# A change to a kernel

A Trainium2 kernel in Tile. Each change is traced through the code before it is run; then its result is given, and at the end why.

## The inputs

From the reference program:

~~~python
D_MODEL = 1024
BATCH = 1
SEQ = 512
DEPTH = 2
N_MIXERS = 4
D_FF = 2816
NORM_EPS = 1e-6
N_SUBLAYERS = 3
N_ADA = 3 * N_SUBLAYERS
POOL_WINDOWS = (2, 4, 8, 16)
POOL_GROUP = D_MODEL // len(POOL_WINDOWS)
POOL_MAX_W = max(POOL_WINDOWS)
FOX_HEADS = 16
FOX_HEAD_DIM = D_MODEL // FOX_HEADS
FOX_BLOCK = 128
S5_GROUP = 16
S5_GROUPS = D_MODEL // S5_GROUP
S5_STATE = 64
S5_DT_MIN = 1e-3
S5_DT_MAX = 1e-1
CONV_WIDTH = 3
LAYERS_PER_MIXER = tuple(len(range(m, DEPTH, N_MIXERS)) for m in range(N_MIXERS))
HEAD_DIM = 64
A_HEADS = 8
B_HEADS = 4
DILATED_CONFIGS = ((128, 1), (512, 4), (2048, 16))
MAX_WINDOW = 2048
Q_BLOCK = 128
A_WIDTH = A_HEADS * HEAD_DIM
B_QK_WIDTH = B_HEADS * 2 * HEAD_DIM
B_V_WIDTH = B_HEADS * 2 * HEAD_DIM
ATTN_IN = 3 * A_WIDTH + 2 * B_QK_WIDTH + B_V_WIDTH
ATTN_OUT = A_WIDTH + B_V_WIDTH
ATTN_SPLITS = (A_WIDTH, 2 * A_WIDTH, 3 * A_WIDTH, 3 * A_WIDTH + B_QK_WIDTH, 3 * A_WIDTH + 2 * B_QK_WIDTH)
LRU_WIDTH = D_MODEL
LRU_BLOCKS = 8
def setup_inputs(seed=0):
    out = dict(first_inputs(seed))
    for name, value in second_inputs(seed + 1).items():
        if name != "x":
            out[name + "_2"] = value
    return out
def setup_inputs(seed=0):
    import zlib
    import numpy as np
    out = dict(_drawn_inputs(seed))
    spreads = {}
    factors = {'norm_g': 3.893,
     'pool_scale': 3.228,
     'fox_q_gain': 8.0,
     'fox_k_gain': 8.0,
     'attn_norm_2': 3.626,
     'a_q_norm_2': 32.708,
     'a_k_norm_2': 40.372,
     'b_q_norm_2': 7.292,
     'b_k_norm_2': 7.352,
     'b_sub_norm_2': 157.857,
     'b_lam_q1_2': 32.448,
     'b_lam_k1_2': 200.0,
     'rec_norm_2': 20.439,
     'rec_conv_b_2': 13.783,
     'rec_gate_a_b_2': 58.646,
     'rec_gate_x_b_2': 57.278,
     'ffn_norm_2': 18.45,
     'ffn_conv_b_2': 31.924}
    for name, (base, spread) in spreads.items():
        noise = np.random.default_rng([zlib.crc32(name.encode()), seed]).standard_normal(out[name].shape)
        drawn = base * np.exp(spread * noise) if base else spread * noise
        out[name] = __import__('jax').numpy.asarray(drawn.astype(out[name].dtype))
    for name, factor in factors.items():
        out[name] = (out[name] * factor).astype(out[name].dtype)
    return out
~~~

## The kernel

This version passes the check below. Parts that the changes do not touch are left out, as marked.

~~~python
import math
import numpy as np
import concourse.bass as bass
from concourse import mybir
F32 = mybir.dt.float32
F32R = mybir.dt.float32r
I32 = mybir.dt.int32
AF = mybir.ActivationFunctionType
ALU = mybir.AluOpType
AX = mybir.AxisListType
P = 128
S = 512
NT = S // P
D = 1024
KD = D // P
EPS = 1e-6
NEG = -1e30
DFF = 2816
FDIM = 3072
CH = 8
NCHUNK = 501
FULL = [(0, S)]
HALVES = [(0, 256), (256, 512)]
VECS = [("ada_b", 144), ("norm_g", 48), ("pool_scale", 8), ("attn_norm_2", 8), ("rec_norm_2", 8),
# ... lines 25 to 28 left out
VOFF = {}
# ... lines 30 to 33 left out
NV = _o
def f32(ap):
    return ap.bitcast(F32)
class Net:
    def __init__(self, tc, ins, out, pools):
        self.tc, self.nc, self.i, self.out = tc, tc.nc, ins, out
        self.con, self.wp, self.act, self.sm, self.ps, self.dr = pools
        self.order = []
        self.cur = None
        self.ada_q = []
        self.n = 0
    def name(self, s):
        self.n += 1
        return f"{s}_{self.n}"
    def slot(self, dt=F32, w=512, s="a"):
        return self.act.tile([P, w], dt, tag="act", name=self.name(s))
    def small(self, w, s="s"):
        return self.sm.tile([P, w], F32, tag=f"sm{w}", name=self.name(s))
    def bank(self, tag, s="ps"):
        return self.ps.tile([P, 512], F32, tag=tag, name=self.name(s))
    def vec(self, name, k=0, n=1):
        o = VOFF[name] + k
        return self.vecs[:, o:o + n]
    def weight(self, *desc):
        nc = self.nc
        n = len(self.order)
        c, k = divmod(n, CH)
        if k == 0:
            with self.tc.high_priority(offset=PRE):
                raw = self.wp.tile([P, CH * P], F32, tag="raw", name=self.name("raw"), bufs=RAWB)
                h = self.wp.tile([P, CH * P], F32R, tag="wh", name=self.name("wh"), bufs=WB)
                l = self.wp.tile([P, CH * P], F32R, tag="wl", name=self.name("wl"), bufs=WB)
                nc.sync.dma_start(raw, self.i["wstream"][c])
                nc.scalar.activation(h, raw, AF.Copy)
                nc.vector.tensor_tensor(l, raw, f32(h), ALU.subtract)
            self.cur = (h, l)
            if self.ada_q:
                self.ada_tile(*self.ada_q.pop(0))
        self.order.append(desc)
        return self.cur[0][:, k * P:(k + 1) * P], self.cur[1][:, k * P:(k + 1) * P]
    def weight2(self, descs):
        for d in descs:
            self.weight(*d)
        k = (len(self.order) - 1) % CH - 1
        return self.cur[0][:, k * P:(k + 2) * P], self.cur[1][:, k * P:(k + 2) * P]
    def mm3(self, out, w, x, start, stop):
        mm = self.nc.tensor.matmul
        mm(out, w[0], x[0], start=start, stop=False)
        mm(out, w[0], x[1], start=False, stop=False)
        mm(out, w[1], x[0], start=False, stop=stop)
    def split(self, y, h, l, hbias=None):
        self.nc.scalar.activation(h, y, AF.Copy)
        self.nc.vector.tensor_tensor(l, y, f32(h), ALU.subtract)
    def ada_tile(self, l, s, comp, k):
        nc = self.nc
        col = (l * 9 + s * 3 + comp) * KD + k
        raw = self.wp.tile([P, D], F32, tag="raw", name=self.name("raw"), bufs=RAWB)
        nc.sync.dma_start(raw, self.i["ada_t"][l, ((s * 3 + comp) * KD + k) * P:((s * 3 + comp) * KD + k + 1) * P, :])
        nc.vector.tensor_tensor_reduce(raw, raw, self.cond, 1.0, self.vec("ada_b", col), ALU.mult, ALU.add,
                                       self.mod[:, col:col + 1])
    def ada_need(self, l, s, comps):
        for comp in comps:
            for k in range(KD):
                self.ada_q.append((l, s, comp, k))
    def ada_flush(self):
        while self.ada_q:
            self.ada_tile(*self.ada_q.pop(0))
    def modcols(self, l, s, comp):
        o = (l * 9 + s * 3 + comp) * KD
        return self.mod[:, o:o + KD]
    def adaln_cols(self, l, s):
        a = self.small(KD, "ada_a")
        self.nc.vector.scalar_tensor_tensor(a, self.modcols(l, s, 1), 1.0, self.vec("norm_g", (l * 3 + s) * KD, KD),
                                            ALU.add, ALU.mult)
        return a, self.modcols(l, s, 0)
    def gate_cols(self, l, s, half):
        c = self.small(KD, "coef")
        nc = self.nc
        if half:
            nc.vector.tensor_scalar(c, self.modcols(l, s, 2), 0.5, 0.5, ALU.mult, ALU.add)
        else:
            nc.vector.tensor_scalar(c, self.modcols(l, s, 2), 1.0, None, ALU.add)
        return c
    def rstd(self, ss, w, n):
        nc = self.nc
        v, y, t = self.small(w, "v"), self.small(w, "y"), self.small(w, "t")
        nc.vector.tensor_scalar(v, ss, 1.0 / n, EPS, ALU.mult, ALU.add)
        nc.vector.tensor_scalar(y.bitcast(I32), v.bitcast(I32), -0.5, 1597463007, ALU.mult, ALU.add)
        for _ in range(3):
            nc.vector.tensor_tensor(t, y, y, ALU.mult)
            nc.vector.scalar_tensor_tensor(t, t, -0.5, v, ALU.mult, ALU.mult)
            nc.vector.scalar_tensor_tensor(y, t, 1.5, y, ALU.add, ALU.mult)
        return y
    def square(self, m, t0, t1, late):
        nc = self.nc
        if m == 0:
            if t0 == 0:
                self.acc = self.slot(s="acc")
            nc.scalar.activation(self.acc[:, t0:t1], self.x[:, 0, t0:t1], AF.Square)
            return
        sq = self.slot(s="sq")
        nc.scalar.activation(sq[:, :t1 - t0], self.x[:, m, t0:t1], AF.Square)
        eng = nc.vector if late else nc.gpsimd
        eng.tensor_tensor(self.acc[:, t0:t1], self.acc[:, t0:t1], sq[:, :t1 - t0], ALU.add)
    def norm(self, gain, shift, split=True):
        nc = self.nc
        hs = [self.slot(F32R, s="hn") for _ in range(KD)] if split else None
        ls = [self.slot(F32R, s="ln") for _ in range(KD)] if split else None
        ys = [self.slot(s="yn") for _ in range(KD)]
        for t0, t1 in HALVES:
# ... lines 144 to 153 left out
            for k in range(KD):
# ... lines 155 to 163 left out
                else:
                    nc.scalar.activation(h, y, AF.Identity, bias=shift[:, k:k + 1])
                    nc.vector.scalar_tensor_tensor(l, y, shift[:, k:k + 1], f32(h), ALU.add, ALU.subtract)
        return list(zip(hs, ls)) if split else ys
    def residual(self, m, t0, t1, ps, coef, final, late=False):
        nc = self.nc
        x = self.x[:, m, t0:t1]
        if coef is None:
            nc.vector.tensor_tensor(x, ps[:, t0:t1], x, ALU.add)
        else:
            nc.vector.scalar_tensor_tensor(x, ps[:, t0:t1], coef[:, m:m + 1], x, ALU.mult, ALU.add)
        if final == "norm":
            self.square(m, t0, t1, late)
        elif final == "out":
            nc.sync.dma_start(self.out[m][:, t0:t1], x)
    def project_out(self, xs, desc, coef, final):
        n = len(xs)
        tail = TAIL if final == "norm" else 0
        for m in range(KD - tail):
            ps = self.bank("mm")
            for k in range(n):
                self.mm3(ps, self.weight(*desc(k, m)), xs[k], k == 0, k == n - 1)
            self.residual(m, 0, S, ps, coef, final)
        if tail:
            ws = {m: [self.weight(*desc(k, m)) for k in range(n)] for m in range(KD - tail, KD)}
            pss = {m: self.bank("mm") for m in ws}
            for t0, t1 in HALVES:
                for m in ws:
                    for k in range(n):
                        self.mm3(pss[m][:, t0:t1], ws[m][k], (xs[k][0][:, t0:t1], xs[k][1][:, t0:t1]), k == 0, k == n - 1)
                    self.residual(m, t0, t1, pss[m], coef, final, late=True)
    def project(self, xs, descs, parts):
        pss = [self.bank("mm") for _ in descs]
        n = len(xs)
# ... lines 198 to 212 left out
        hn = self.norm(a, shift)
# ... lines 214 to 230 left out
    def pool(self):
# ... lines 232 to 234 left out
        coef = self.gate_cols(0, 1, False)
        nc.vector.tensor_tensor(coef, coef, self.vec("pool_scale", 0, KD), ALU.mult)
        xs = []
        for k in range(KD):
            w = 2 << (k // 2)
            cur, d = ys[k], 1
            while d < w:
# ... lines 242 to 245 left out
                cur, d = nxt, 2 * d
            nc.vector.tensor_tensor(cur[:, :w - 1], cur[:, :w - 1], self.rcnt[:, :w - 1], ALU.mult)
            nc.vector.tensor_tensor(cur[:, :w - 1], cur[:, :w - 1], ys[k][:, :w - 1], ALU.subtract)
            nc.vector.scalar_tensor_tensor(cur[:, w - 1:], cur[:, w - 1:], 1.0 / w, ys[k][:, w - 1:], ALU.mult, ALU.subtract)
            h, l = self.slot(F32R), self.slot(F32R)
            self.split(cur, h, l)
            xs.append((h, l))
        for m in range(KD):
            g, e = divmod(m, 2)
            ps = self.bank("mm")
            for k in range(2):
                self.mm3(ps, self.weight("pool_w", (0, g), k, e), xs[2 * g + k], k == 0, k == 1)
            self.residual(m, 0, S, ps, coef, "norm")
    def proj_tok(self, hn, desc):
        pss = [self.bank("mm") for _ in range(2)]
        mm = self.nc.tensor.matmul
        for k in range(KD):
            wh, wl = self.weight2(desc(k))
            for i in range(NT):
                o = pss[i // 2][:, (i % 2) * 256:(i % 2) * 256 + 256]
                xh, xl = hn[k][0][:, i * P:(i + 1) * P], hn[k][1][:, i * P:(i + 1) * P]
                mm(o, xh, wh, start=k == 0 and i % 2 == 0, stop=False)
                mm(o, xh, wl, start=False, stop=False)
                mm(o, xl, wh, start=False, stop=k == KD - 1 and i % 2 == 1)
        return pss
    def proj_v(self, hn, desc):
        vs = []
        for i, ps in enumerate(self.proj_tok(hn, desc)):
            v = self.slot(s="v")
            (self.nc.scalar.copy if i else self.nc.vector.tensor_copy)(v, ps)
            vs.append(v)
        return lambda j, c, w: vs[j // 2][:, (j % 2) * 256 + c:(j % 2) * 256 + c + w]
    def proj_qk(self, hn, desc, gq, gk):
        nc = self.nc
        raws = []
        ss = self.small(16, "ss")
        for b, ps in enumerate(self.proj_tok(hn, desc)):
            raw = self.slot(s="qk")
            nc.scalar.copy(raw, ps)
            sq = self.slot(s="sq")
            nc.gpsimd.tensor_tensor(sq, raw, raw, ALU.mult)
            nc.vector.tensor_reduce(ss[:, b * 8:(b + 1) * 8], sq.rearrange("p (h e)->p h e", e=64), AX.X, ALU.add)
            raws.append(raw)
        r = self.rstd(ss, 16, 64)
        for b, raw in enumerate(raws):
            v = raw.rearrange("p (h e)->p h e", e=64)
            nc.vector.tensor_tensor(v, v, r[:, b * 8:(b + 1) * 8].unsqueeze(2).broadcast_to([P, 8, 64]), ALU.mult)
        out = []
        for b, g in ((0, gq), (1, gk)):
            t = self.bank("t")
            for i in range(NT):
                c = (i % 2) * 256 + b * P
                nc.tensor.transpose(t[:, i * P:(i + 1) * P], raws[i // 2][:, c:c + P], self.ident)
            h, l = self.slot(F32R, s="qkh"), self.slot(F32R, s="qkl")
            nc.scalar.activation(h, t, AF.Identity, scale=g)
            nc.vector.scalar_tensor_tensor(l, t, g, f32(h), ALU.mult, ALU.subtract)
            out.append((h, l))
        return out
    def scores(self, qk, j, bias):
        nc = self.nc
        q, k = qk
        o = 64 * j
        nmax, rs = self.small(4, "nmax"), self.small(4, "rs")
        ps = []
        for i in range(NT):
            n = P * (i + 1)
            s = self.bank("s", "score")
            qh, ql = (t[o:o + 64, i * P:(i + 1) * P] for t in q)
            kh, kl = (t[o:o + 64, :n] for t in k)
            nc.tensor.matmul(s[:, :n], qh, kh, start=True, stop=False)
            nc.tensor.matmul(s[:, :n], qh, kl, start=False, stop=False)
            nc.tensor.matmul(s[:, :n], ql, kh, start=False, stop=True)
            p = self.slot(s="p")
            init = 3e38
            for c, b in bias(i):
                w = b.shape[1]
                nc.vector.tensor_tensor_reduce(p[:, c:c + w], s[:, c:c + w], b, -1.0, init, ALU.add, ALU.min,
                                               nmax[:, i:i + 1])
                init = nmax[:, i:i + 1]
            nc.scalar.activation(p[:, :n], p[:, :n], AF.Exp, bias=nmax[:, i:i + 1], scale=-1.0,
                                 accum_out=rs[:, i:i + 1])
            ps.append(p)
        return ps, rs
    def values(self, ps, v, o):
        nc = self.nc
        pts = []
        for j in range(NT):
            t = self.bank("t", "pt")
            for i in range(j, NT):
                nc.tensor.transpose(t[:, (i - j) * P:(i - j + 1) * P], ps[i][:, j * P:(j + 1) * P], self.ident)
            pt = self.slot(s="pt")
            n = (NT - j) * P
            (nc.scalar.copy if j % 2 else nc.vector.tensor_copy)(pt[:, :n], t[:, :n])
            pts.append(pt)
        for i in range(NT):
            for j in range(i + 1):
                nc.tensor.matmul(o(i), pts[j][:, (i - j) * P:(i - j + 1) * P], v(j), start=j == 0, stop=j == i)
    def out_pair(self, ot):
        nc = self.nc
        t = self.bank("t")
        for i in range(NT):
            nc.tensor.transpose(t[:, i * P:(i + 1) * P], ot[:, i * P:(i + 1) * P], self.ident)
        h, l = self.slot(F32R, s="oh"), self.slot(F32R, s="ol")
        nc.scalar.copy(h, t)
        nc.vector.tensor_tensor(l, t, f32(h), ALU.subtract)
        return h, l
    def plain_pair(self, qk, bias2, v):
        nc = self.nc
        o = self.bank("o")
        ov = o.rearrange("p (i h e)->p i h e", i=NT, h=2)
        rc = self.small(8, "rc")
        rcv = rc.rearrange("p (i h)->p i h", h=2)
        for hh in range(2):
            ps, rs = self.scores(qk, hh, bias2[hh])
            nc.vector.reciprocal(rcv[:, :, hh], rs)
            self.values(ps, lambda t, hh=hh: v(t, hh), lambda i, hh=hh: ov[:, i, hh, :])
        ot = self.slot(s="ot")
        nc.vector.tensor_tensor(ot.rearrange("p (g e)->p g e", e=64), o.rearrange("p (g e)->p g e", e=64),
                                rc.unsqueeze(2).broadcast_to([P, 8, 64]), ALU.mult)
        return ot
    def fox(self):
        nc = self.nc
        a, shift = self.adaln_cols(1, 1)
        hn = self.norm(a, shift)
        gq = self.small(1, "gq")
        nc.vector.tensor_scalar(gq, self.vec("fox_q_gain"), 0.125, None, ALU.mult)
        gk = self.vec("fox_k_gain")
        W = "fox_w_in"
        pf = self.bank("mm")
        for k in range(KD):
            self.mm3(pf, self.weight(W, (0,), k, 24), hn[k], k == 0, k == KD - 1)
        z, e, mn = self.slot(), self.slot(), self.slot()
        nh = 16
        nc.scalar.activation(z[:nh], pf[:nh], AF.Identity, bias=self.vec("fox_b_f")[:nh])
        nc.scalar.activation(e[:nh], z[:nh], AF.Abs)
        nc.scalar.activation(e[:nh], e[:nh], AF.Exp, scale=-1.0)
        nc.scalar.activation(e[:nh], e[:nh], AF.Ln, bias=1.0)
        nc.vector.tensor_scalar(mn[:nh], z[:nh], 0.0, None, ALU.min)
        nc.vector.tensor_tensor(e[:nh], e[:nh], mn[:nh], ALU.subtract)
        cum = self.slot(s="cum")
        nc.vector.tensor_tensor_scan(cum[:nh], self.ones_row[:nh], e[:nh], 0.0, ALU.mult, ALU.add)
        cumd = self.dr.tile([nh, S], F32, tag="cum", name=self.name("cumd"))
        nc.sync.dma_start(cumd, cum[:nh])
        ots = []
        for p in range(8):
            if p % 2 == 0:
                v = self.proj_v(hn, lambda k: [(W, (0,), k, 16 + p), (W, (0,), k, 17 + p)])
            t = self.proj_qk(hn, lambda k: [(W, (0,), k, p), (W, (0,), k, 8 + p)], gq, gk)
            biases = []
            for hh in range(2):
                head = 2 * p + hh
                b = self.slot(s="fb")
                nc.sync.dma_start(b, cumd[head:head + 1, :].broadcast_to([P, S]))
                bt = self.slot(s="fbt")
                nc.gpsimd.tensor_tensor(bt.rearrange("p (i e)->p i e", i=NT), b.rearrange("p (i e)->p i e", i=NT),
                                        self.tri.unsqueeze(1).broadcast_to([P, NT, P]), ALU.add)
                def bias(i, b=b, bt=bt):
                    d = (i * P, bt[:, i * P:(i + 1) * P])
                    return [(0, b[:, :i * P]), d] if i else [d]
                biases.append(bias)
            c0 = (p % 2) * P
            ots.append(self.plain_pair(t, biases, lambda j, hh, v=v, c0=c0: v(j, c0 + hh * 64, 64)))
        outs = [self.out_pair(ot) for ot in ots]
        coef = self.gate_cols(1, 1, False)
        self.project_out(outs, lambda k, m: ("fox_w_o", (0,), k, m), coef, "norm")
    def toeplitz(self, h):
        b = self.slot(s="tb")
        self.nc.sync.dma_start(b, self.i["toep"][h])
        return lambda i: [(0, b[:, S - P * (i + 1):])]
    def hybrid(self):
        nc = self.nc
        hn = self.norm(self.vec("attn_norm_2", 0, KD), None)
        W = "attn_w_in_2"
        gs = {}
        for n in "ab":
            g = self.small(1, "gq")
            nc.vector.tensor_scalar(g, self.vec(f"{n}_q_norm_2"), 0.125, None, ALU.mult)
            gs[n] = (g, self.vec(f"{n}_k_norm_2"))
        lv = self.lamv
        ls = self.small(4, "lam")
        junk = self.slot()
        for t in range(2):
            nc.vector.tensor_tensor_reduce(junk[:, :64], lv[:, 128 * t:128 * t + 64], lv[:, 128 * t + 64:128 * t + 128],
                                           1.0, 0.0, ALU.mult, ALU.add, ls[:, t:t + 1])
        nc.scalar.activation(ls[:, :2], ls[:, :2], AF.Exp)
        nlam = self.small(1, "nlam")
        lam_init = 0.8 - 0.6 * math.exp(-0.3 * 0)
        nc.vector.tensor_tensor(nlam, ls[:, 1:2], ls[:, 0:1], ALU.subtract)
        nc.vector.tensor_scalar(nlam, nlam, -lam_init, None, ALU.add)
        ots = []
        for p in range(4):
            if p % 2 == 0:
                v = self.proj_v(hn, lambda k: [(W, (0,), k, 8 + p), (W, (0,), k, 9 + p)])
            t = self.proj_qk(hn, lambda k: [(W, (0,), k, p), (W, (0,), k, 4 + p)], *gs["a"])
            biases = [self.toeplitz(2 * p + hh) for hh in range(2)]
            c0 = (p % 2) * P
            ots.append(self.plain_pair(t, biases, lambda j, hh, v=v, c0=c0: v(j, c0 + hh * 64, 64)))
        for h in range(4):
            if h % 2 == 0:
                v = self.proj_v(hn, lambda k: [(W, (0,), k, 20 + h), (W, (0,), k, 21 + h)])
            t = self.proj_qk(hn, lambda k: [(W, (0,), k, 12 + h), (W, (0,), k, 16 + h)], *gs["b"])
            bias = self.toeplitz(8 + h)
            p0, r0 = self.scores(t, 0, bias)
            p1, r1 = self.scores(t, 1, bias)
            mix, rc = self.small(4, "mix"), self.small(4, "rc")
            nc.vector.reciprocal(mix, r1)
            nc.vector.scalar_tensor_tensor(mix, r0, nlam, mix, ALU.mult, ALU.mult)
            nc.vector.reciprocal(rc, r0)
            for i in range(NT):
                n = P * (i + 1)
                nc.vector.scalar_tensor_tensor(p0[i][:, :n], p1[i][:, :n], mix[:, i:i + 1], p0[i][:, :n], ALU.mult, ALU.add)
            o = self.bank("o")
            c0 = (h % 2) * P
            self.values(p0, lambda j, v=v, c0=c0: v(j, c0, P), lambda i: o[:, i * P:(i + 1) * P])
            ot, sq = self.slot(s="ot"), self.slot(s="osq")
            o3, ot3 = (u.rearrange("p (i e)->p i e", i=NT) for u in (o, ot))
            nc.vector.tensor_tensor(ot3, o3, rc.unsqueeze(2).broadcast_to([P, NT, P]), ALU.mult)
            nc.gpsimd.tensor_tensor(sq, ot, ot, ALU.mult)
            ss = self.small(4, "oss")
            nc.vector.tensor_reduce(ss, sq.rearrange("p (i e)->p i e", i=NT), AX.X, ALU.add)
            r = self.rstd(ss, 4, 2 * 64)
            nc.vector.tensor_tensor(ot3, ot3, r.unsqueeze(2).broadcast_to([P, NT, P]), ALU.mult)
            nc.vector.scalar_tensor_tensor(ot3, ot3, 1.0 - lam_init, self.bsub.unsqueeze(1).broadcast_to([P, NT, P]),
                                           ALU.mult, ALU.mult)
            ots.append(ot)
        outs = [self.out_pair(ot) for ot in ots]
        self.project_out(outs, lambda k, m: ("attn_w_out_2", (0,), k, m), None, "norm")
    def conv_into(self, c, ps, wname, w0, stride, width, bias, k):
        nc = self.nc
        tap = lambda t: self.vec(wname, w0 + t * stride + k)
        nc.scalar.activation(c, ps, AF.Identity, bias=bias, scale=tap(width - 1))
        for s in range(1, width):
            nc.vector.scalar_tensor_tensor(c[:, s:], ps[:, :S - s], tap(width - 1 - s), c[:, s:], ALU.mult, ALU.add)
    def conv_ffn(self, l):
        nc = self.nc
        hn = self.norm(self.vec("ffn_norm_2", l * KD, KD), None)
        nj = FDIM // P
        groups = [range(0, 12), range(12, nj)]
# ... lines 484 to 506 left out
        nc.scalar.activation(e, e, AF.Exp, scale=-1.0)
# ... lines 508 to 520 left out
    def recurrent(self):
# ... lines 522 to 524 left out
        hn = self.norm(self.vec("rec_norm_2", 0, KD), None)
        W = "rec_w_in_2"
# ... lines 527 to 551 left out
        aa, last = [], sig
# ... lines 553 to 561 left out
        outs = []
# ... lines 563 to 575 left out
    def load(self):
        nc, i, con = self.nc, self.i, self.con
        self.cond = con.tile([P, D], F32, name="cond")
        nc.sync.dma_start(self.cond, i["c"].broadcast_to([P, D]))
        nc.scalar.activation(self.cond, self.cond, AF.Silu)
        self.x = con.tile([P, KD, S], F32, name="xres")
        for k in range(KD):
            nc.sync.dma_start(self.x[:, k, :], i["xt"][k])
        self.vecs = con.tile([P, NV], F32, name="vecs")
        nc.sync.dma_start(self.vecs, i["vecs"])
        self.ident = con.tile([P, P], F32, name="ident")
        nc.sync.dma_start(self.ident, i["ident"])
        self.tri = con.tile([P, P], F32, name="tri")
        nc.sync.dma_start(self.tri, i["tri"])
        self.rcnt = con.tile([P, 16], F32, name="rcnt")
        nc.sync.dma_start(self.rcnt, i["rcnt"])
        self.lamv = con.tile([P, 256], F32, name="lamv")
        nc.sync.dma_start(self.lamv, i["lamv"].broadcast_to([P, 256]))
        self.bsub = con.tile([P, P], F32, name="bsub")
        nc.sync.dma_start(self.bsub, i["b_sub_norm"].broadcast_to([P, P]))
        self.mod = con.tile([P, 144], F32, name="mod")
        self.ones = con.tile([P, 1], F32, name="ones")
        nc.vector.memset(self.ones, 1.0)
        self.ones_row = con.tile([16, S], F32, name="ones_row")
# ... lines 600 to 627 left out
PRE = 300
MMB = 3
TB = 2
RAWB = 4
WB = 5
ACTB = 58
TAIL = 1
HEAD = 1
def build(tc, ins, out):
    with tc.tile_pool(name="con", bufs=1) as con, \
            tc.tile_pool(name="wp", bufs=4) as wp, \
            tc.tile_pool(name="act", bufs=ACTB) as act, \
            tc.tile_pool(name="sm", bufs=10) as sm, \
            tc.tile_pool(name="dr", bufs=1, space=bass.MemoryType.DRAM) as dr, \
            tc.tile_pool(name="pmm", bufs=MMB, space=bass.MemoryType.PSUM) as pmm, \
            tc.tile_pool(name="paux", bufs=2, space=bass.MemoryType.PSUM) as paux, \
            tc.tile_pool(name="pt", bufs=TB, space=bass.MemoryType.PSUM) as pt, \
            tc.tile_pool(name="po", bufs=1, space=bass.MemoryType.PSUM) as po:
        class Banks:
            def tile(self, shape, dt, tag, name):
                return {"mm": pmm, "s": paux, "t": pt, "o": po}[tag].tile(shape, dt, tag=tag, name=name)
        net = Net(tc, ins, out, (con, wp, act, sm, Banks(), dr))
        net.go()
        assert len(net.order) == NCHUNK * CH, len(net.order)
    return net.order
def cols(v):
    v = np.asarray(v).reshape(-1, P)
    return v.T
# ... lines 656 to 661 left out
    toep = []
# ... lines 663 to 666 left out
    tri = np.where(np.arange(P)[:, None] >= np.arange(P)[None, :], 0.0, NEG)
    rcnt = np.broadcast_to(1.0 / np.arange(1, 17), (P, 16))
    f = lambda a: np.ascontiguousarray(a, dtype=np.float32)
    return dict(toep=f(np.stack(toep)), tri=f(tri), rcnt=f(rcnt), ident=np.eye(P, dtype=np.float32))
SHAPES = dict(wstream=(NCHUNK, P, CH * P), ada_t=(2, 9 * D, D), xt=(KD, P, S), c=(1, D), vecs=(P, NV),
              lamv=(1, 256), b_sub_norm=(1, P), toep=(12, P, S), tri=(P, P), rcnt=(P, 16), ident=(P, P))
def pack(inputs, order):
    a = {k: np.asarray(v) for k, v in inputs.items()}
    f = np.ascontiguousarray
# ... lines 676 to 680 left out
    vec = np.zeros((P, NV), np.float32)
# ... lines 682 to 696 left out
def kernel(**inputs):
# ... lines 698 to 701 left out
    ins = {k: nc.dram_tensor(f"in_{k}_dram", s, F32, kind="ExternalInput").ap() for k, s in SHAPES.items()}
    out = nc.dram_tensor("out_0_dram", (KD, P, S), F32, kind="ExternalOutput").ap()
    with tile.TileContext(nc) as tc:
        order = build(tc, ins, out)
# ... lines 706 to 710 left out
~~~

## The check

Each version is built for the chip and then run in the instruction-level simulator with its race detector on. The run must end, and the outputs must be finite and agree with the reference within bounds. A version can fail by a data race, a semaphore race, a deadlock, NaN or inf, wrong values, a read of memory that it has not written, or a refusal by the build. The simulator fills memory that was never written with NaN and refuses most reads of bytes that still belong to an earlier tile. Tile gives a tile its slot at its first write; tiles of one tag take their slots in the order in which the code first writes them, while other ready work may be reordered; a deadlock over slots is found when the kernel is built. The race detector takes semaphore waits and drains, with what follows from them, as order. Queue order serves between TensorE's matmuls and transposes, except in the row-tile case below; on another engine it does not order a compute instruction's write after an earlier compute instruction's read, whatever the distance. It also counts as data races, when nothing orders them, two engines on one PSUM bank and 32-partition quadrant, reads included; two matmuls from different row tiles of one tiling mode into one bank and quadrant; and two Pool instructions in which different Q7 cores both read or both write the same 16 partitions, the cores being counted from each operand's start partition. A wait on an engine's compute instruction covers its earlier compute instructions. Most reads of SBUF or PSUM bytes last written under another tensor's name are refused, padding included.

## Change 1, to the kernel above

~~~diff
--- before.py
+++ after.py
@@ -47,6 +47,8 @@
         return f"{s}_{self.n}"
     def slot(self, dt=F32, w=512, s="a"):
         return self.act.tile([P, w], dt, tag="act", name=self.name(s))
+    def ahead(self, tag):
+        return self.act.tile([P, S], F32, tag=tag, name=self.name(tag), bufs=FBB)
     def small(self, w, s="s"):
         return self.sm.tile([P, w], F32, tag=f"sm{w}", name=self.name(s))
     def bank(self, tag, s="ps"):
@@ -176,10 +178,10 @@
             self.square(m, t0, t1, late)
         elif final == "out":
             nc.sync.dma_start(self.out[m][:, t0:t1], x)
-    def project_out(self, xs, desc, coef, final):
+    def project_out(self, xs, desc, coef, final, m0=0):
         n = len(xs)
         tail = TAIL if final == "norm" else 0
-        for m in range(KD - tail):
+        for m in range(m0, KD - tail):
             ps = self.bank("mm")
             for k in range(n):
                 self.mm3(ps, self.weight(*desc(k, m)), xs[k], k == 0, k == n - 1)
@@ -256,42 +258,65 @@
             for k in range(2):
                 self.mm3(ps, self.weight("pool_w", (0, g), k, e), xs[2 * g + k], k == 0, k == 1)
             self.residual(m, 0, S, ps, coef, "norm")
-    def proj_tok(self, hn, desc):
-        pss = [self.bank("mm") for _ in range(2)]
+    @staticmethod
+    def weave(main, fill):
+        tm, tf = sum(c for c, _ in main) or 1.0, sum(c for c, _ in fill)
+        dm = df = 0.0
+        k = 0
+        for c, fn in main:
+            fn()
+            dm += c
+            while k < len(fill) and df + 0.5 * fill[k][0] <= tf * dm / tm:
+                df += fill[k][0]
+                fill[k][1]()
+                k += 1
+        for _, fn in fill[k:]:
+            fn()
+    def proj_units(self, hn, desc, done):
+        pss = []
         mm = self.nc.tensor.matmul
-        for k in range(KD):
-            wh, wl = self.weight2(desc(k))
-            for i in range(NT):
-                o = pss[i // 2][:, (i % 2) * 256:(i % 2) * 256 + 256]
+        cur = {}
+        def unit(k, b):
+            if k == 0:
+                pss.append(self.bank("mm"))
+            if b == 0:
+                cur["w"] = self.weight2(desc(k))
+            wh, wl = cur["w"]
+            for i in (2 * b, 2 * b + 1):
+                o = pss[b][:, (i % 2) * 256:(i % 2) * 256 + 256]
                 xh, xl = hn[k][0][:, i * P:(i + 1) * P], hn[k][1][:, i * P:(i + 1) * P]
                 mm(o, xh, wh, start=k == 0 and i % 2 == 0, stop=False)
                 mm(o, xh, wl, start=False, stop=False)
                 mm(o, xl, wh, start=False, stop=k == KD - 1 and i % 2 == 1)
-        return pss
-    def proj_v(self, hn, desc):
-        vs = []
-        for i, ps in enumerate(self.proj_tok(hn, desc)):
-            v = self.slot(s="v")
-            (self.nc.scalar.copy if i else self.nc.vector.tensor_copy)(v, ps)
-            vs.append(v)
-        return lambda j, c, w: vs[j // 2][:, (j % 2) * 256 + c:(j % 2) * 256 + c + w]
-    def proj_qk(self, hn, desc, gq, gk):
+            if k == KD - 1 and b == 1:
+                done(pss)
+        return [(0.65, lambda k=k, b=b: unit(k, b)) for k in range(KD) for b in range(2)]
+    def v_units(self, hn, desc, out):
+        def done(pss):
+            vs = []
+            for i, ps in enumerate(pss):
+                v = self.slot(s="v")
+                (self.nc.scalar.copy if i else self.nc.vector.tensor_copy)(v, ps)
+                vs.append(v)
+            out.append(lambda j, c, w: vs[j // 2][:, (j % 2) * 256 + c:(j % 2) * 256 + c + w])
+        return self.proj_units(hn, desc, done)
+    def qk_units(self, hn, desc, gq, gk, out):
         nc = self.nc
         raws = []
-        ss = self.small(16, "ss")
-        for b, ps in enumerate(self.proj_tok(hn, desc)):
-            raw = self.slot(s="qk")
-            nc.scalar.copy(raw, ps)
-            sq = self.slot(s="sq")
-            nc.gpsimd.tensor_tensor(sq, raw, raw, ALU.mult)
-            nc.vector.tensor_reduce(ss[:, b * 8:(b + 1) * 8], sq.rearrange("p (h e)->p h e", e=64), AX.X, ALU.add)
-            raws.append(raw)
-        r = self.rstd(ss, 16, 64)
-        for b, raw in enumerate(raws):
-            v = raw.rearrange("p (h e)->p h e", e=64)
-            nc.vector.tensor_tensor(v, v, r[:, b * 8:(b + 1) * 8].unsqueeze(2).broadcast_to([P, 8, 64]), ALU.mult)
-        out = []
-        for b, g in ((0, gq), (1, gk)):
+        def done(pss):
+            ss = self.small(16, "ss")
+            for b, ps in enumerate(pss):
+                raw = self.slot(s="qk")
+                nc.scalar.copy(raw, ps)
+                sq = self.slot(s="sq")
+                nc.gpsimd.tensor_tensor(sq, raw, raw, ALU.mult)
+                nc.vector.tensor_reduce(ss[:, b * 8:(b + 1) * 8], sq.rearrange("p (h e)->p h e", e=64), AX.X, ALU.add)
+                raws.append(raw)
+            r = self.rstd(ss, 16, 64)
+            for b, raw in enumerate(raws):
+                v = raw.rearrange("p (h e)->p h e", e=64)
+                nc.vector.tensor_tensor(v, v, r[:, b * 8:(b + 1) * 8].unsqueeze(2).broadcast_to([P, 8, 64]), ALU.mult)
+        def turn(b, g):
             t = self.bank("t")
             for i in range(NT):
                 c = (i % 2) * 256 + b * P
@@ -300,14 +325,16 @@
             nc.scalar.activation(h, t, AF.Identity, scale=g)
             nc.vector.scalar_tensor_tensor(l, t, g, f32(h), ALU.mult, ALU.subtract)
             out.append((h, l))
-        return out
-    def scores(self, qk, j, bias):
-        nc = self.nc
-        q, k = qk
+        return self.proj_units(hn, desc, done), [(0.43, lambda: turn(0, gq)), (0.43, lambda: turn(1, gk))]
+    def score_units(self, qk, j, bias, ps, nrs):
+        nc = self.nc
         o = 64 * j
-        nmax, rs = self.small(4, "nmax"), self.small(4, "rs")
-        ps = []
-        for i in range(NT):
+        def unit(i):
+            q, k = qk
+            if i == 0:
+                nrs.append(self.small(4, "nmax"))
+                nrs.append(self.small(4, "rs"))
+            nmax, rs = nrs
             n = P * (i + 1)
             s = self.bank("s", "score")
             qh, ql = (t[o:o + 64, i * P:(i + 1) * P] for t in q)
@@ -325,11 +352,13 @@
             nc.scalar.activation(p[:, :n], p[:, :n], AF.Exp, bias=nmax[:, i:i + 1], scale=-1.0,
                                  accum_out=rs[:, i:i + 1])
             ps.append(p)
-        return ps, rs
-    def values(self, ps, v, o):
+        return [(0.17 * (i + 1), lambda i=i: unit(i)) for i in range(NT)]
+    def value_units(self, ps, v, o, first, last):
         nc = self.nc
         pts = []
-        for j in range(NT):
+        def turn(j):
+            if j == 0:
+                first()
             t = self.bank("t", "pt")
             for i in range(j, NT):
                 nc.tensor.transpose(t[:, (i - j) * P:(i - j + 1) * P], ps[i][:, j * P:(j + 1) * P], self.ident)
@@ -337,32 +366,116 @@
             n = (NT - j) * P
             (nc.scalar.copy if j % 2 else nc.vector.tensor_copy)(pt[:, :n], t[:, :n])
             pts.append(pt)
-        for i in range(NT):
+        def unit(i):
             for j in range(i + 1):
                 nc.tensor.matmul(o(i), pts[j][:, (i - j) * P:(i - j + 1) * P], v(j), start=j == 0, stop=j == i)
-    def out_pair(self, ot):
-        nc = self.nc
-        t = self.bank("t")
-        for i in range(NT):
-            nc.tensor.transpose(t[:, i * P:(i + 1) * P], ot[:, i * P:(i + 1) * P], self.ident)
-        h, l = self.slot(F32R, s="oh"), self.slot(F32R, s="ol")
-        nc.scalar.copy(h, t)
-        nc.vector.tensor_tensor(l, t, f32(h), ALU.subtract)
-        return h, l
-    def plain_pair(self, qk, bias2, v):
-        nc = self.nc
-        o = self.bank("o")
-        ov = o.rearrange("p (i h e)->p i h e", i=NT, h=2)
-        rc = self.small(8, "rc")
-        rcv = rc.rearrange("p (i h)->p i h", h=2)
+            if i == NT - 1:
+                last()
+        return ([(0.11 * (NT - j), lambda j=j: turn(j)) for j in range(NT)]
+                + [(0.21 * (i + 1), lambda i=i: unit(i)) for i in range(NT)])
+    def out_units(self, ot, outs):
+        def unit():
+            t = self.bank("t")
+            for i in range(NT):
+                self.nc.tensor.transpose(t[:, i * P:(i + 1) * P], ot[:, i * P:(i + 1) * P], self.ident)
+            h, l = self.slot(F32R, s="oh"), self.slot(F32R, s="ol")
+            self.nc.scalar.copy(h, t)
+            self.nc.vector.tensor_tensor(l, t, f32(h), ALU.subtract)
+            outs.append((h, l))
+        return [(0.43, unit)]
+    def plain_pair(self, qk, bias2, v, ots):
+        nc = self.nc
+        st = {}
+        heads = []
         for hh in range(2):
-            ps, rs = self.scores(qk, hh, bias2[hh])
-            nc.vector.reciprocal(rcv[:, :, hh], rs)
-            self.values(ps, lambda t, hh=hh: v(t, hh), lambda i, hh=hh: ov[:, i, hh, :])
-        ot = self.slot(s="ot")
-        nc.vector.tensor_tensor(ot.rearrange("p (g e)->p g e", e=64), o.rearrange("p (g e)->p g e", e=64),
-                                rc.unsqueeze(2).broadcast_to([P, 8, 64]), ALU.mult)
-        return ot
+            ps, nrs = [], []
+            def first(hh=hh, nrs=nrs):
+                if hh == 0:
+                    st["o"] = self.bank("o")
+                    st["rc"] = self.small(8, "rc")
+                nc.vector.reciprocal(st["rc"].rearrange("p (i h)->p i h", h=2)[:, :, hh], nrs[1])
+            def last(hh=hh):
+                if hh == 0:
+                    return
+                ot = self.slot(s="ot")
+                nc.vector.tensor_tensor(ot.rearrange("p (g e)->p g e", e=64), st["o"].rearrange("p (g e)->p g e", e=64),
+                                        st["rc"].unsqueeze(2).broadcast_to([P, 8, 64]), ALU.mult)
+                ots.append(ot)
+            heads.append((self.score_units(qk, hh, lambda i, hh=hh: bias2()[hh](i), ps, nrs),
+                          self.value_units(ps, lambda j, hh=hh: v(j, hh),
+                                           lambda i, hh=hh: st["o"].rearrange("p (i h e)->p i h e", i=NT, h=2)[:, i, hh, :],
+                                           first, last)))
+        return heads
+    def diff_head(self, qk, bias, v, nlam, lam_init, ots):
+        nc = self.nc
+        p0, p1, n0, n1 = [], [], [], []
+        st = {}
+        def first():
+            mix, rc = self.small(4, "mix"), self.small(4, "rc")
+            nc.vector.reciprocal(mix, n1[1])
+            nc.vector.scalar_tensor_tensor(mix, n0[1], nlam, mix, ALU.mult, ALU.mult)
+            nc.vector.reciprocal(rc, n0[1])
+            for i in range(NT):
+                n = P * (i + 1)
+                nc.vector.scalar_tensor_tensor(p0[i][:, :n], p1[i][:, :n], mix[:, i:i + 1], p0[i][:, :n], ALU.mult, ALU.add)
+            st["o"], st["rc"] = self.bank("o"), rc
+        def last():
+            ot, sq = self.slot(s="ot"), self.slot(s="osq")
+            o3, ot3 = (u.rearrange("p (i e)->p i e", i=NT) for u in (st["o"], ot))
+            nc.vector.tensor_tensor(ot3, o3, st["rc"].unsqueeze(2).broadcast_to([P, NT, P]), ALU.mult)
+            nc.gpsimd.tensor_tensor(sq, ot, ot, ALU.mult)
+            ss = self.small(4, "oss")
+            nc.vector.tensor_reduce(ss, sq.rearrange("p (i e)->p i e", i=NT), AX.X, ALU.add)
+            r = self.rstd(ss, 4, 2 * 64)
+            nc.vector.tensor_tensor(ot3, ot3, r.unsqueeze(2).broadcast_to([P, NT, P]), ALU.mult)
+            nc.vector.scalar_tensor_tensor(ot3, ot3, 1.0 - lam_init, self.bsub.unsqueeze(1).broadcast_to([P, NT, P]),
+                                           ALU.mult, ALU.mult)
+            ots.append(ot)
+        s0, s1 = self.score_units(qk, 0, lambda i: bias()(i), p0, n0), self.score_units(qk, 1, lambda i: bias()(i), p1, n1)
+        return [(s0 + s1, self.value_units(p0, v, lambda i: st["o"][:, i * P:(i + 1) * P], first, last))]
+    def attend(self, pairs, extra, wo):
+        n = len(pairs)
+        ots = []
+        heads = [p["heads"](ots) for p in pairs]
+        tv = []
+        qp, qt = pairs[0]["qk"]
+        self.weave(qp + extra + (pairs[0]["v"] or []) + qt, [])
+        vpend = []
+        outs = []
+        for p in range(n):
+            fill = []
+            if p + 1 < n:
+                qp, qt = pairs[p + 1]["qk"]
+                fill += qp
+                if pairs[p + 1]["v"]:
+                    vpend = vpend + pairs[p + 1]["v"]
+                    fill += vpend
+                    vpend = []
+                elif p + 2 < n and pairs[p + 2]["v"]:
+                    u = pairs[p + 2]["v"]
+                    fill += u[:8]
+                    pairs[p + 2]["v"] = u[8:]
+                fill += qt
+            main = []
+            for su, vu in heads[p]:
+                if len(su) == 4:
+                    order = [(su, 0), (tv, 0), (su, 1), (tv, 1), (su, 2), (tv, 2), (tv, 3), (su, 3), (tv, 4), (tv, 5), (tv, 6), (tv, 7)]
+                else:
+                    order = [x for i in range(8) for x in ((su, i), (tv, i))]
+                main += [l[i] for l, i in order if i < len(l)]
+                tv = vu
+            if p + 1 == n:
+                head = [u for i in range(n - 2) for u in [(0.43, lambda i=i: self.out_units(ots[i], outs)[0][1]())]]
+                units, rest = wo(outs)
+                allf = head + units
+                cut = len(allf) * 2 // 3
+                self.weave(main, allf[:cut])
+                main = tv
+                fill = allf[cut:]
+            self.weave(main, fill)
+        for i in range(n - 2, n):
+            self.out_units(ots[i], outs)[0][1]()
+        rest(outs)
     def fox(self):
         nc = self.nc
         a, shift = self.adaln_cols(1, 1)
@@ -371,45 +484,67 @@
         nc.vector.tensor_scalar(gq, self.vec("fox_q_gain"), 0.125, None, ALU.mult)
         gk = self.vec("fox_k_gain")
         W = "fox_w_in"
-        pf = self.bank("mm")
-        for k in range(KD):
-            self.mm3(pf, self.weight(W, (0,), k, 24), hn[k], k == 0, k == KD - 1)
-        z, e, mn = self.slot(), self.slot(), self.slot()
         nh = 16
-        nc.scalar.activation(z[:nh], pf[:nh], AF.Identity, bias=self.vec("fox_b_f")[:nh])
-        nc.scalar.activation(e[:nh], z[:nh], AF.Abs)
-        nc.scalar.activation(e[:nh], e[:nh], AF.Exp, scale=-1.0)
-        nc.scalar.activation(e[:nh], e[:nh], AF.Ln, bias=1.0)
-        nc.vector.tensor_scalar(mn[:nh], z[:nh], 0.0, None, ALU.min)
-        nc.vector.tensor_tensor(e[:nh], e[:nh], mn[:nh], ALU.subtract)
-        cum = self.slot(s="cum")
-        nc.vector.tensor_tensor_scan(cum[:nh], self.ones_row[:nh], e[:nh], 0.0, ALU.mult, ALU.add)
-        cumd = self.dr.tile([nh, S], F32, tag="cum", name=self.name("cumd"))
-        nc.sync.dma_start(cumd, cum[:nh])
-        ots = []
+        st = {}
+        def gate():
+            pf = self.bank("mm")
+            for k in range(KD):
+                self.mm3(pf, self.weight(W, (0,), k, 24), hn[k], k == 0, k == KD - 1)
+            z, e, mn = self.slot(), self.slot(), self.slot()
+            nc.scalar.activation(z[:nh], pf[:nh], AF.Identity, bias=self.vec("fox_b_f")[:nh])
+            nc.scalar.activation(e[:nh], z[:nh], AF.Abs)
+            nc.scalar.activation(e[:nh], e[:nh], AF.Exp, scale=-1.0)
+            nc.scalar.activation(e[:nh], e[:nh], AF.Ln, bias=1.0)
+            nc.vector.tensor_scalar(mn[:nh], z[:nh], 0.0, None, ALU.min)
+            nc.vector.tensor_tensor(e[:nh], e[:nh], mn[:nh], ALU.subtract)
+            cum = self.slot(s="cum")
+            nc.vector.tensor_tensor_scan(cum[:nh], self.ones_row[:nh], e[:nh], 0.0, ALU.mult, ALU.add)
+            st["cum"] = self.dr.tile([nh, S], F32, tag="cum", name=self.name("cumd"))
+            nc.sync.dma_start(st["cum"], cum[:nh])
+        def biases(p):
+            if ("b", p) not in st:
+                st["b", p] = []
+                for head in (2 * p, 2 * p + 1):
+                    b = self.ahead("fb")
+                    nc.sync.dma_start(b, st["cum"][head:head + 1, :].broadcast_to([P, S]))
+                    bt = self.ahead("fbt")
+                    nc.gpsimd.tensor_tensor(bt.rearrange("p (i e)->p i e", i=NT), b.rearrange("p (i e)->p i e", i=NT),
+                                            self.tri.unsqueeze(1).broadcast_to([P, NT, P]), ALU.add)
+                    def bias(i, b=b, bt=bt):
+                        d = (i * P, bt[:, i * P:(i + 1) * P])
+                        return [(0, b[:, :i * P]), d] if i else [d]
+                    st["b", p].append(bias)
+            return st["b", p]
+        pairs = []
+        vout = []
         for p in range(8):
+            qk = []
+            d = dict(v=None)
             if p % 2 == 0:
-                v = self.proj_v(hn, lambda k: [(W, (0,), k, 16 + p), (W, (0,), k, 17 + p)])
-            t = self.proj_qk(hn, lambda k: [(W, (0,), k, p), (W, (0,), k, 8 + p)], gq, gk)
-            biases = []
-            for hh in range(2):
-                head = 2 * p + hh
-                b = self.slot(s="fb")
-                nc.sync.dma_start(b, cumd[head:head + 1, :].broadcast_to([P, S]))
-                bt = self.slot(s="fbt")
-                nc.gpsimd.tensor_tensor(bt.rearrange("p (i e)->p i e", i=NT), b.rearrange("p (i e)->p i e", i=NT),
-                                        self.tri.unsqueeze(1).broadcast_to([P, NT, P]), ALU.add)
-                def bias(i, b=b, bt=bt):
-                    d = (i * P, bt[:, i * P:(i + 1) * P])
-                    return [(0, b[:, :i * P]), d] if i else [d]
-                biases.append(bias)
-            c0 = (p % 2) * P
-            ots.append(self.plain_pair(t, biases, lambda j, hh, v=v, c0=c0: v(j, c0 + hh * 64, 64)))
-        outs = [self.out_pair(ot) for ot in ots]
+                d["v"] = self.v_units(hn, lambda k, p=p: [(W, (0,), k, 16 + p), (W, (0,), k, 17 + p)], vout)
+            d["qk"] = self.qk_units(hn, lambda k, p=p: [(W, (0,), k, p), (W, (0,), k, 8 + p)], gq, gk, qk)
+            d["heads"] = lambda ots, p=p, qk=qk: self.plain_pair(
+                qk, lambda: biases(p), lambda j, hh: vout[p // 2](j, (p % 2) * P + hh * 64, 64), ots)
+            pairs.append(d)
         coef = self.gate_cols(1, 1, False)
-        self.project_out(outs, lambda k, m: ("fox_w_o", (0,), k, m), coef, "norm")
+        with self.tc.manual_schedule(engines={self.nc.tensor.engine}):
+            self.attend(pairs, [(5.2, gate)], lambda outs: self.wo_units(outs, ("fox_w_o", (0,)), coef))
+    def wo_units(self, outs, w, coef):
+        early = 6
+        pss = {}
+        def unit(m, k):
+            if k == 0:
+                pss[m] = self.bank("mm")
+            self.mm3(pss[m], self.weight(*w, k, m), outs[k], k == 0, k == KD - 1)
+        def rest(outs):
+            for m in range(3):
+                for k in range(early, KD):
+                    unit(m, k)
+                self.residual(m, 0, S, pss[m], coef, "norm")
+            self.project_out(outs, lambda k, m: (*w, k, m), coef, "norm", m0=3)
+        return [(0.65, lambda m=m, k=k: unit(m, k)) for m in range(3) for k in range(early)], rest
     def toeplitz(self, h):
-        b = self.slot(s="tb")
+        b = self.ahead("fb")
         self.nc.sync.dma_start(b, self.i["toep"][h])
         return lambda i: [(0, b[:, S - P * (i + 1):])]
     def hybrid(self):
@@ -432,44 +567,32 @@
         lam_init = 0.8 - 0.6 * math.exp(-0.3 * 0)
         nc.vector.tensor_tensor(nlam, ls[:, 1:2], ls[:, 0:1], ALU.subtract)
         nc.vector.tensor_scalar(nlam, nlam, -lam_init, None, ALU.add)
-        ots = []
-        for p in range(4):
+        st = {}
+        def toep(h):
+            if h not in st:
+                st[h] = self.toeplitz(h)
+            return st[h]
+        pairs = []
+        vout = []
+        for p in range(8):
+            qk = []
+            d = dict(v=None)
+            b = p >= 4
+            e = p % 4
             if p % 2 == 0:
-                v = self.proj_v(hn, lambda k: [(W, (0,), k, 8 + p), (W, (0,), k, 9 + p)])
-            t = self.proj_qk(hn, lambda k: [(W, (0,), k, p), (W, (0,), k, 4 + p)], *gs["a"])
-            biases = [self.toeplitz(2 * p + hh) for hh in range(2)]
-            c0 = (p % 2) * P
-            ots.append(self.plain_pair(t, biases, lambda j, hh, v=v, c0=c0: v(j, c0 + hh * 64, 64)))
-        for h in range(4):
-            if h % 2 == 0:
-                v = self.proj_v(hn, lambda k: [(W, (0,), k, 20 + h), (W, (0,), k, 21 + h)])
-            t = self.proj_qk(hn, lambda k: [(W, (0,), k, 12 + h), (W, (0,), k, 16 + h)], *gs["b"])
-            bias = self.toeplitz(8 + h)
-            p0, r0 = self.scores(t, 0, bias)
-            p1, r1 = self.scores(t, 1, bias)
-            mix, rc = self.small(4, "mix"), self.small(4, "rc")
-            nc.vector.reciprocal(mix, r1)
-            nc.vector.scalar_tensor_tensor(mix, r0, nlam, mix, ALU.mult, ALU.mult)
-            nc.vector.reciprocal(rc, r0)
-            for i in range(NT):
-                n = P * (i + 1)
-                nc.vector.scalar_tensor_tensor(p0[i][:, :n], p1[i][:, :n], mix[:, i:i + 1], p0[i][:, :n], ALU.mult, ALU.add)
-            o = self.bank("o")
-            c0 = (h % 2) * P
-            self.values(p0, lambda j, v=v, c0=c0: v(j, c0, P), lambda i: o[:, i * P:(i + 1) * P])
-            ot, sq = self.slot(s="ot"), self.slot(s="osq")
-            o3, ot3 = (u.rearrange("p (i e)->p i e", i=NT) for u in (o, ot))
-            nc.vector.tensor_tensor(ot3, o3, rc.unsqueeze(2).broadcast_to([P, NT, P]), ALU.mult)
-            nc.gpsimd.tensor_tensor(sq, ot, ot, ALU.mult)
-            ss = self.small(4, "oss")
-            nc.vector.tensor_reduce(ss, sq.rearrange("p (i e)->p i e", i=NT), AX.X, ALU.add)
-            r = self.rstd(ss, 4, 2 * 64)
-            nc.vector.tensor_tensor(ot3, ot3, r.unsqueeze(2).broadcast_to([P, NT, P]), ALU.mult)
-            nc.vector.scalar_tensor_tensor(ot3, ot3, 1.0 - lam_init, self.bsub.unsqueeze(1).broadcast_to([P, NT, P]),
-                                           ALU.mult, ALU.mult)
-            ots.append(ot)
-        outs = [self.out_pair(ot) for ot in ots]
-        self.project_out(outs, lambda k, m: ("attn_w_out_2", (0,), k, m), None, "norm")
+                v0 = (20 if b else 8) + e
+                d["v"] = self.v_units(hn, lambda k, v0=v0: [(W, (0,), k, v0), (W, (0,), k, v0 + 1)], vout)
+            q0, k0 = (12 + e, 16 + e) if b else (e, 4 + e)
+            d["qk"] = self.qk_units(hn, lambda k, q0=q0, k0=k0: [(W, (0,), k, q0), (W, (0,), k, k0)], *gs["b" if b else "a"], qk)
+            if b:
+                d["heads"] = lambda ots, p=p, qk=qk, e=e: self.diff_head(
+                    qk, lambda: toep(8 + e), lambda j: vout[p // 2](j, (p % 2) * P, P), nlam, lam_init, ots)
+            else:
+                d["heads"] = lambda ots, p=p, qk=qk: self.plain_pair(
+                    qk, lambda: [toep(2 * p), toep(2 * p + 1)], lambda j, hh: vout[p // 2](j, (p % 2) * P + hh * 64, 64), ots)
+            pairs.append(d)
+        with self.tc.manual_schedule(engines={self.nc.tensor.engine}):
+            self.attend(pairs, [], lambda outs: self.wo_units(outs, ("attn_w_out_2", (0,)), None))
     def conv_into(self, c, ps, wname, w0, stride, width, bias, k):
         nc = self.nc
         tap = lambda t: self.vec(wname, w0 + t * stride + k)
@@ -630,7 +753,8 @@
 TB = 2
 RAWB = 4
 WB = 5
-ACTB = 58
+ACTB = 52
+FBB = 3
 TAIL = 1
 HEAD = 1
 def build(tc, ins, out):
~~~

### Trace

1. Hunks in order.
 - `ahead`: new helper in the `act` pool, tags `fb`/`fbt`, `FBB` buffers of [128, 512] F32.
 - `project_out`: new start index `m0`.
 - `weave`, `proj_units`, `v_units`, `qk_units`: projections become 16 closures each; two `mm` banks are taken lazily; `t` banks for the turns.
 - `score_units`, `value_units`, `out_units`: closures over `s`, `t`, `o` banks, `act` slots and `sm4` tiles.
 - `plain_pair`, `diff_head`, `attend`: assemble and interleave the units of eight pairs.
 - `fox`, `wo_units`, `toeplitz`, `hybrid`: build the pairs and run `attend` under `manual_schedule` for the tensor engine; `wo_units` opens three `mm` banks early.
 - Constants: `ACTB` 58 to 52, `FBB = 3`. `MMB = 3` is not touched.

2. Space. Tag `act` loses 6 slots of 2048 bytes, 12288 bytes. Tags `fb` and `fbt` gain 3 slots each, 6 × 2048 = 12288 bytes. The sum is unchanged. PSUM is `MMB` 3 + `paux` 2 + `TB` 2 + `po` 1 = 8 banks, all of them; the Trainium skill gives eight 2 KiB banks per partition (PSUM page). No ninth bank can be borrowed.

3. Bias tiles. Does `FBB = 3` hold two heads per pair? In `fox`, `biases(p)` runs at pair p's first score unit and takes two `fb` and two `fbt`. Pair 0 takes slots 0, 1; pair 1 takes 2 and then 0, whose readers are pair 0's head 0 scores, issued wholly in trip 0's `main`. No bias reader waits on a later bias. `st["cum"]` is written by `gate`, which is in `extra` and so precedes the first score unit. In `hybrid` each diff head takes one `fb`. This closes.

4. Closure values. Do closures see the right indices? `p=p`, `qk=qk`, `v0=v0`, `q0=q0`, `e=e`, `hh=hh` are bound as defaults. `vout[p // 2]` in `d["heads"]` takes the bound `p`. `score_units` unpacks `q, k = qk` inside `unit`, after both turns have appended. `nrs` is filled at `i == 0` and read in `first`, which belongs to `tv` of the next group. These are written before being read.

5. Bank `o`. Pair 0 head 0 calls `first`, which takes `o`; head 1 ends with `last`, which reads it into `ot`. The next pair's `first` comes only in the following value group. One buffer suffices. `t` banks: each turn fills one bank and evacuates it at once with `act` copies; two buffers serve.

6. Early output projection. At p = 7, `head` has `n - 2` = 6 out units and `units` has 3 × 6 = 18; `cut` = 24·2//3 = 16. `ots` 0 to 5 exist, as pair 5's value units ran in trip 6. `unit(m, k)` reads `outs[k]`, k < 6, after all six head units. Three `mm` banks stay open until `rest`; no other projection runs then, and `rest` closes m = 0 before `project_out` takes a bank. This holds with three banks.

7. The `mm` banks in the earlier trips. Setup: `qp + extra + v + qt` runs sequentially with an empty fill, so qk(0) takes two banks and returns them after `nc.scalar.copy(raw, ps)`, `gate` takes one, v(0) takes two and returns them. `done(pss)` is what reads them, at `k == KD - 1 and b == 1`.

8. Trip p = 0. `pairs[1]["v"]` is None, as 1 is odd. `p + 2 = 2` has v units, so `fill += u[:8]` and `pairs[p + 2]["v"] = u[8:]`. The unit list is ordered k outer, b inner: `u[:8]` is k = 0..3, b = 0, 1. So `pss.append(self.bank("mm"))` runs twice at k = 0 and the matmuls with `start=True` write both banks. The fill is qk(1), 16 units with two banks, completed and copied out; then v(2) takes two banks, and only half its accumulation is issued. `done` for v(2) is not called in this trip, so the two banks have readers and writers still to come.

9. Trip p = 1. `qp, qt = pairs[2]["qk"]` and `fill += qp` come first; then `pairs[2]["v"]`, which is `u[8:]`, is added behind. qk(2) `unit(0, 0)` takes the third and last `mm` bank. qk(2) `unit(0, 1)` appends another `mm` tile and its first matmul needs a fourth bank. Banks in use: two by v(2), one by qk(2) b = 0.

10. Can any bank be freed at that point? v(2)'s banks are freed by its copies after k = 7, whose matmuls are units `u[8:]`, emitted after all 16 qk(2) units. qk(2)'s own first bank is freed by `done` after its k = 7, b = 1, also after the stuck matmul. qk(1)'s banks were already returned and are counted as free before. So the demand is 4 against 3.

11. Could the scheduler move v(2)'s remaining matmuls ahead? In an unrestricted schedule other ready work may be reordered, and v(2)'s tail needs no new `mm` bank. But the calls sit inside `with self.tc.manual_schedule(engines={self.nc.tensor.engine})`, which by its name and argument keeps TensorE in the written order; the `weave` construction depends on just that. The body of that builder method is not printed, which leaves some doubt. In written order the stuck matmul stands in front of the only matmuls that could release a bank. The Trainium skill also states that MATMULs start and complete in program order (tensor engine page), so the chip offers no escape once the stream is fixed.

12. Does it recur elsewhere? Trips 2 and 4 split v(4) and v(6) the same way. `hybrid` has the same pair layout. The `fox` trip 1 case is met first. The lines left out do not alter the `mm` pool's size: `MMB = 3` is printed.

13. Remaining places. The v half across trips reuses `cur["w"]` per unit group, and the trip boundary falls between k = 3 and k = 4 with b = 0 fetching new weights, so no stale weight view is kept. Accumulation flags stay one `start` per bank, at `i % 2 == 0`, as before; the second half of the bank overwrites under cleared bits. The values would be sound if the schedule existed.

14. Weighing. No data hazard or wrong value was found in the traced lines. The one fault is a slot cycle in tag `mm`: v(2) half open holds two banks, qk(2) asks for two more out of three, and the release lies behind the request in TensorE's fixed order. It would be found when the kernel is built. The doubt is confined to how strictly `manual_schedule` fixes that order. The forecast is a deadlock.

Verdict before the run: it deadlocks (chance of passing: 12 in 100).

### Result

The version deadlocked.

~~~text
DeadlockException: Deadlock detected!
Tile fb_1553_9288 (needed by I-9289, InstDMACopy from kernel.py::509) is waiting for a slot of tag 'fb' of pool 'act' (bufs=3); all of that tag's slots are held by fb_1481_8927, fb_1483_8931, fb_1551_9284.
Tile wh_1602_9533 (needed by I-9536, InstActivation from kernel.py::69) is waiting for a slot of tag 'wh' of pool 'wp' (bufs=5); all of that tag's slots are held by wh_1489_8947, wh_1505_9044, wh_1531_9175, wh_1559_9304, wh_1575_9401.
Tile raw_1698_10015 (needed by I-10018, InstDMACopy from kernel.py::68) is waiting for a slot of tag 'raw' of pool 'wp' (bufs=4); all of that tag's slots are held by raw_1601_9532, raw_1628_9658, raw_1644_9755, raw_1670_9886.
Tile ps_1491_8958 (needed by I-8959, InstMatmult from kernel.py::288) is waiting for a slot of tag 'mm' of pool 'pmm' (bufs=3); all of that tag's slots are held by ps_1466_8836, ps_1470_8850, ps_1487_8945.
If the tiles on a line above must be live at the same time, raise bufs= for their tag or give some of them another tag.
  line 828, in kernel: with tile.TileContext(nc) as tc:
~~~

## Trying a fix

Steps 8 to 10 found it: in tag mm (bufs=3), ps_1466 and ps_1470 are v(2)'s half-built banks, ps_1487 is qk(2)'s first, and ps_1491 its second. The fb, wh and raw lines follow from stopped TensorE. The half-done v must finish before qk opens, in both callers.

~~~diff
--- before.py
+++ after.py
@@ -450,5 +450,5 @@
                 if pairs[p + 1]["v"]:
                     vpend = vpend + pairs[p + 1]["v"]
-                    fill += vpend
+                    fill = vpend + fill
                     vpend = []
                 elif p + 2 < n and pairs[p + 2]["v"]:
~~~

Trips 1, 3 and 5 now finish v's last eight units and copy both banks out before qk asks for two, so at most two mm banks are open there. The v tiles live slightly longer; a count of act tiles in code order stays below ACTB = 52. The left-out go() leaves a risk: gate_cols now reads mod before the attention, perhaps while ada_q still holds those columns. The bank cycle itself closes. Chance of passing: 83 in 100.

The patched version passed the check.

The run confirms that issuing the `vpend` units before the query/key units closes the `mm` cycle in both callers, and that the earlier `gate_cols` read passes. It does not measure the count of `act` tiles, and the patched version was not run on a chip. The patch cures the fault for the check. The split of the value units stays; in trips 1, 3 and 5 the query/key units start later in the fill. Both callers share `attend`, so no other printed place needs mending.

## Why change 1 failed

The deciding rule is slot arithmetic from the code: where TensorE order is fixed by hand, the matmuls that let a PSUM bank be released must be written before any matmul that needs that bank's slot. Before the change `proj_tok` wrote each accumulation whole, and `proj_v` and `proj_qk` copied both banks out before another projection asked for any, so two of the three `mm` banks sufficed.

On a chip. The build stops while the instructions are being ordered, so no program exists and nothing reaches a chip.

The trace in hindsight. Steps 8 to 10 decided it, and they hold. Step 11 leaned on `manual_schedule`, whose body is not printed; the reported wait of the `mm` matmul fits the fixed TensorE order it assumed. Step 12's repeats for v(4), v(6) and `hybrid` follow from the code, and the patched version, which reorders them all through the shared `attend`, builds. The `fb` wait does not contradict step 3, since the missing readers likely sit behind the stuck matmul; `FBB = 3` is unchanged in the patched version, which passed.

To carry over. When accumulation units are split across groups and TensorE order is fixed by hand, count the PSUM banks held open at each group boundary, and check that units which close enough of them come before any matmul that would need more banks than the tag has.
